# A change to a kernel

A Trainium2 kernel in raw Bass. Each change is traced through the code before it is run; then its result is given, and at the end why.

## The inputs

From the reference program:

~~~python
D_MODEL = 1024
BATCH = 1
SEQ = 512
DEPTH = 2
N_HEADS = 16
HEAD_DIM = 64
A_HEADS = 8
B_HEADS = 8
MOBA_BLOCK = 256
MOBA_TOPK = 3
MOBA_Q_CHUNK = 64
IDX_HEADS = 16
IDX_DIM = 64
DSA_TOPK_MAX = 256
DSA_Q_CHUNK = 128
DILATED_PATTERNS = ((128, 1), (512, 4), (2048, 16))
REL_BUCKETS = 32
REL_MAX_DIST = 128
D_FF = 2816
CONV_WIDTH = 3
RMS_EPS = 1e-6
DEPTH_2 = 1
CTX_LEN = 256
GRID_W = 64
BRANCH_WIDTH = 512
N_BRANCH = 3
A_KV_HEADS = 2
WINDOW = 128
B_KV_HEADS = 2
C_HEADS = 4
C_DK = 128
C_DV = 128
CHUNK = 64
BLOCK = 128
CONV_W = 3
ROPE_THETA = 10000.0
AXIS_ROPE_DIM = HEAD_DIM // 2
N_MOD = 6
EPS = 1e-6
NEG_BIG = -1e30
PROJ_SIZES = (A_HEADS * HEAD_DIM, A_KV_HEADS * HEAD_DIM, A_KV_HEADS * HEAD_DIM,
              B_HEADS * HEAD_DIM, B_KV_HEADS * HEAD_DIM, B_KV_HEADS * HEAD_DIM,
              C_HEADS * C_DK, C_HEADS * C_DK, C_HEADS * C_DK, C_HEADS * C_DV, C_HEADS * C_DV,
              N_BRANCH * D_MODEL)
PROJ_WIDTH = sum(PROJ_SIZES)
def setup_inputs(seed=0):
    out = dict(first_inputs(seed))
    for name, value in second_inputs(seed + 1).items():
        if name != "x":
            out[name + "_2"] = value
    return out
def setup_inputs(seed=0):
    import zlib
    import numpy as np
    out = dict(_drawn_inputs(seed))
    spreads = {}
    factors = {'idx_k_norm': 4.696,
     'attn_norm': 2.96,
     'final_norm': 2.809,
     'ctx_2': 4.4,
     'b_mod_2': 2.826,
     'norm_mix_2': 7.284,
     'norm_ffn_2': 9.971,
     'sink_a_2': 8.0,
     'qn_b_2': 8.0,
     'kn_b_2': 8.0,
     'gn_c_2': 8.0,
     'b_dw_2': 23.633}
    for name, (base, spread) in spreads.items():
        noise = np.random.default_rng([zlib.crc32(name.encode()), seed]).standard_normal(out[name].shape)
        drawn = base * np.exp(spread * noise) if base else spread * noise
        out[name] = jnp.asarray(drawn.astype(out[name].dtype))
    for name, factor in factors.items():
        out[name] = (out[name] * factor).astype(out[name].dtype)
    return out
~~~

## The kernel

This version passes the check below. Parts that the changes do not touch are left out, as marked.

~~~python
import math
from contextlib import ExitStack
import numpy as np
import concourse.bass as bass
from concourse import mybir
F = mybir.dt.float32
R = mybir.dt.float32r
U8 = mybir.dt.uint8
ALU = mybir.AluOpType
ACT = mybir.ActivationFunctionType
AX = mybir.AxisListType
S = 512
D = 1024
KD = 8
DFF = 2816
HALF = 11
# ... lines 17 to 21 left out
TOEP = 640
LEVELS = (64, 32, 16, 8, 4, 2, 1)
N_SLOT = HALF * 128
# ... lines 25 to 47 left out
        for half in range(2):
# ... lines 49 to 83 left out
    def up(self, step, by=1):
        self.n += by
        self.value[step] = self.n
        return self.sem, by
    def at(self, step):
        return self.sem, 0 if self.counting else self.value[step]
# ... lines 90 to 97 left out
        self.do, self.seen = do, {}
    def wait_ge(self, sem, value):
        if self.seen.get(id(sem), 0) < value:
            self.do.wait_ge(sem, value)
            self.seen[id(sem)] = value
def build(nc, t, out):
    ctx = ExitStack()
    with ctx:
        build_in(nc, t, out, ctx)
def build_in(nc, t, out, ctx):
    signals = []
    def signal(name):
        signals.append(Signal(ctx.enter_context(nc.semaphore(name))))
        return signals[-1]
# ... lines 112 to 115 left out
    def sb(name, shape, dt=F, at=None):
        n = int(np.prod(shape[1:])) * (1 if dt == U8 else 4)
        n = (n + 63) // 64 * 64
        if at is None:
            off = top[0]
            top[0] += n
        else:
            off = at
        assert off + n <= nc.sbuf_usable_end, (name, off + n)
        return nc.alloc_sbuf_tensor_at(name, list(shape), dt, offset=off)
    psum = ctx.enter_context(nc.psum_tensor("psum", [128, 4096], F))
    ps = [psum[:, i * 1024:i * 1024 + 1024] for i in range(4)]
    bank = [psum[:, i * 512:i * 512 + 512] for i in range(8)]
# ... lines 129 to 137 left out
    hH = sb("hH", [128, KD, S], R)
    hL = sb("hL", [128, KD, S], R)
    NR, NH = 3, 3
    ring_at = top[0]
    rawb = [sb(f"raw{i}", [128, N_SLOT]) for i in range(NR)]
    wHb = [sb(f"wH{i}", [128, N_SLOT], R) for i in range(NH)]
    wLb = [sb(f"wL{i}", [128, N_SLOT], R) for i in range(NH)]
# ... lines 145 to 147 left out
    modT = sb("modT", [128, 48, 2])
    sc1 = sb("sc1", [128, 64])
    sq = [sb(f"sq{i}", [128, S]) for i in range(2)]
    rs = sb("rs", [128, S])
    hf = [sb(f"hf{i}", [128, S]) for i in range(2)]
    eps_t = sb("eps_t", [128, 1])
    mn = sb("mn", [128, 16, 4])
    den = sb("den", [128, 16, 4])
    ssum = sb("ssum", [128, S])
    mark1 = top[0]
# ... lines 158 to 184 left out
    cbc1 = sb("cbc1", [128, D])
    ctx_at = top[0]
    mjunk = sb("mjunk", [128, D])
    ctxT = sb("ctxT", [128, KD, CTX], at=ctx_at)
    sq_eps = sb("sq_eps", [128, S], at=ctx_at)
    top[0] = ctx_at + 8192
    cbc = [sb("cbc0", [128, D]), cbc1]
# ... lines 192 to 197 stand in the diff
    hcH = sb("hcH", [128, KD, CTX], R, at=hc_at)
    hcL = sb("hcL", [128, KD, CTX], R, at=hc_at + 8192)
    top[0] = mark1
# ... lines 201 to 254 left out
    mH = sb("mH", [128, KD, S], R)
    mLs = [sb(f"mL{k}", [128, S], R) for k in range(7)] + [sb("mL7", [128, S], R, at=hc_at + 8192)]
# ... lines 257 to 266 left out
    def C(name, a=0, b=None):
        lo, hi = CN[name]
        return cn[:, lo + a:(hi if b is None else lo + b)]
# ... lines 270 to 279 left out
    w_hi, w_lo, gemm = signal("w_hi"), signal("w_lo"), signal("gemm")
    ev_a, ev_v = signal("ev_a"), signal("ev_v")
    eps_s, x_s, sq_s, ss_v, ss_p, tot = (signal(x) for x in ("eps_s", "x_s", "sq_s", "ss_v", "ss_p", "tot"))
    rs_ln, rs_s, hf_s, hh_s, hs_s, hl_v, hl_p = (
        signal(x) for x in ("rs_ln", "rs_s", "hf_s", "hh_s", "hs_s", "hl_v", "hl_p"))
    tab, tab_v = signal("tab"), signal("tab_v")
    ik_sq, ik_mm, ik_ln, ik_rs, ik_k, ik_t, ik_w = (
        signal(x) for x in ("ik_sq", "ik_mm", "ik_ln", "ik_rs", "ik_k", "ik_t", "ik_w"))
# ... lines 288 to 294 left out
    cv_a, cv_v, sg_a, sg_p, gh_s, gl_s = (signal(x) for x in ("cv_a", "cv_v", "sg_a", "sg_p", "gh_s", "gl_s"))
    sg2, sgv = signal("sg2"), signal("sgv")
    d_c, mo_c, mo_v = several("d_c", 2), signal("mo_c"), signal("mo_v")
    bl, rr_mm, rr_a = signal("bl"), signal("rr_mm"), signal("rr_a")
    rp_mm, rp_u, rp_c, rp_d = (signal(x) for x in ("rp_mm", "rp_u", "rp_c", "rp_d"))
    hn_s, hn_mm, hn_ln, hn_rs, hn_x = (signal(x) for x in ("hn_s", "hn_mm", "hn_ln", "hn_rs", "hn_x"))
    t6_mm, t6_c = signal("t6_mm"), signal("t6_c")
    g_k, g_fa, g_fv, g_fe, g_lt, g_lh, g_ll = (signal("g_" + x) for x in ("k", "fa", "fv", "fe", "lt", "lh", "ll"))
    g_kt, g_cu, g_e, g_kd, g_dc, g_E, g_kv, g_st = (
# ... lines 304 to 309 stand in the diff
    units = weight_units()
    at = {u: n for n, u in enumerate(units)}
# ... lines 312 to 319 stand in the diff
    def low_at(n):
        return w_lo.at(n)
    def sp_raw(sp, n):
        if n < len(units):
            if n >= NR:
                sp.wait_ge(*low_at(n - NR))
            sp.do.dma_start(flat_of(rawb, n), t[units[n][0]][units[n][1]]).then_inc(*d_raw[n % NR].up(n, 16))
# ... lines 327 to 333 stand in the diff
        if n < len(units):
            ve.wait_ge(*w_hi.at(n))
            ve.do.tensor_tensor(flat_of(wLb, n), flat_of(rawb, n), flat_of(wHb, n).bitcast(F),
                                ALU.subtract).then_inc(*w_lo.up(n))
    def pe_steps(pe, n, parts, group):
        H, L, kt = tiles_of(wHb, n), tiles_of(wLb, n), size(n)[0]
        pe.wait_ge(*low_at(n))
        for k in range(kt):
            for high, low, o, ready in parts:
# ... lines 343 to 345 left out
                ins = pe.do.matmul(o, L[:, k, :], high(k), start=False, stop=k == kt - 1)
            if k == kt - 1:
                ins.then_inc(*gemm.up(n))
            if k % group == group - 1:
                yield
    def pe_unit(pe, n, *parts):
        for _ in pe_steps(pe, n, parts, size(n)[0]):
            pass
    def tiles(z):
# ... lines 355 to 361 stand in the diff
        return high, low, o, ready
    def c_part(pe, o):
        high, low, ready = norm_ready(pe, "ctx", (hcH, hcL))
        return high, low, o, ready
    def ac_square(ac, z, k, x):
        dst = ssum if k == 0 else sq[k % 2]
        if k >= 3:
            ac.wait_ge(*(ss_v if z == "attn0" else ss_p).at((z, k - 2)))
        ac.do.activation(dst[:, :x.shape[1]], x, ACT.Square).then_inc(*sq_s.up((z, k)))
    def add_square(lane, own, z, k, n):
        lane.wait_ge(*sq_s.at((z, k)))
        if k > 1:
            lane.wait_ge(*own.at((z, k - 1)))
        lane.do.tensor_tensor(ssum[:, :n], ssum[:, :n], sq[k % 2][:, :n], ALU.add).then_inc(*own.up((z, k)))
    def pe_total(pe, z, n):
        pe.wait_ge(*(ss_v if z == "attn0" else ss_p).at((z, 5)))
        pe.do.matmul(bank[7][:, :n], C("ones"), ssum[:, :n], start=True, stop=False)
        pe.wait_ge(*sq_s.at((z, 6)))
        pe.do.matmul(bank[7][:, :n], C("ones"), sq[0][:, :n], start=False, stop=False)
        pe.wait_ge(*sq_s.at((z, 7)))
        pe.do.matmul(bank[7][:, :n], C("ones"), sq[1][:, :n], start=False, stop=True).then_inc(*tot.up(z))
    def ac_scale(ac, z, n, to=rs):
        ac.wait_ge(*tot.at(z))
        ac.wait_ge(*eps_s.at(0))
        ac.do.activation(to[:, :n], bank[7][:, :n], ACT.Ln, scale=1.0 / D,
# ... lines 387 to 426 stand in the diff
        ve.wait_ge(*hh_s.at((z, k)))
        ve.do.scalar_tensor_tensor(hL[:, k, :], xt(k), M(z, k, k + 1), hH[:, k, :].bitcast(F), ALU.mult,
                                   ALU.subtract).then_inc(*hl_v.up((z, k)))
    def pe_factor(pe, layer):
        pe.wait_ge(*rs_s.at(f"attn{layer}"))
        for i in range(4):
            ins = pe.do.transpose(bank[7][:, i * 16:i * 16 + 16], rs[0:16, i * 128:i * 128 + 128],
                                  C("ident", 0, 16)[0:16, :])
# ... lines 435 to 440 left out
    def xt(k):
        return XT[:, k, :]
# ... lines 443 to 500 left out
        def __init__(self, layer, u, name, index, kind, c, half=0):
# ... lines 502 to 524 left out
    def layer_order(a):
        if a.layer == 1:
            out_ = [("ticks", 24)]
            per = [(3, 3)] * 28 + [(2, 2)] * 6 + [(0, 0)]
            last = 8 + 32
        else:
# ... lines 531 to 534 left out
            last = 2 + 32
# ... lines 536 to 540 left out
        for what, n in layer_order(a):
# ... lines 542 to 554 left out
    def pe_fill(pe, layer):
# ... lines 556 to 560 left out
        def mixed(half):
            def ready(k):
                pe.wait_ge(*at_low.at((attn[layer].key, 4 * half + k)))
            return lambda k: mixH[:, 4 * half + k, :], lambda k: mixL[:, 4 * half + k, :], ready
        for x in fill[layer]:
# ... lines 566 to 569 left out
            if x.kind == "wo":
                high, low, ready = mixed(x.half)
                part = (high, low, x.bank, ready)
            else:
                part = h_part(pe, f"attn{layer}", x.bank[0:16, :] if x.kind == "wi" else x.bank)
# ... lines 575 to 589 left out
    def ac_fill(ac, layer):
        def turn(x):
# ... lines 592 to 595 left out
            for b in range(4):
                ins = ac.do.activation(vR[:, x.c % 3, b, :], x.bank[:, b * 128:b * 128 + 128], ACT.Identity,
                                       scale=rsT[:, b, 0:1])
# ... lines 599 to 739 left out
    def ac_index(ac, n):
        W = index_item(n)[2]
# ... lines 742 to 744 left out
        ac.do.activation(rl[:, n % 2, :, :W], ps[2 + n % 2].rearrange("p (u n) -> p u n", u=2)[:, :, :W], ACT.Relu,
                         scale=0.125).then_inc(*sc_rl.up(n))
# ... lines 747 to 780 left out
    def wide_parts(s, u):
        g, _, i = wide_at(s)
# ... lines 783 to 871 left out
    def ac_wide(ac):
        for s in range(wide_n + 2):
            if s < wide_n:
                g, c, i = wide_at(s)
                lo, hi = g, 1 + wide_width(s)
                for u in range(2):
                    h = 8 * g + 2 * c + u
                    ac.wait_ge(*at_m.at(("wide", s, u)))
                    ac.do.activation(SP[:, s % 2, u, lo:hi], SP[:, s % 2, u, lo:hi], ACT.Exp, scale=-1.0,
                                     bias=mn[:, h:h + 1, i], accum_out=den[:, h:h + 1, i]).then_inc(*at_x.up(("wide", s, u)))
# ... lines 882 to 891 left out
            if s >= 2 and (s - 2) % 4 == 3:
                q = s - 2
                g, c, _ = wide_at(q)
# ... lines 895 to 900 left out
    def ve_wide(ve):
        for s in range(wide_n + 2):
            if s < wide_n:
                g, c, i = wide_at(s)
                W = wide_width(s)
# ... lines 906 to 911 left out
                for u in range(2):
# ... lines 913 to 916 left out
                    bias = nothing[:, 0:1].to_broadcast([128, W]) if g else band[:, 128:640] if i == 0 else band[:, 0:W]
# ... lines 918 to 921 left out
            if s < wide_n:
                g, c, i = wide_at(s)
                W = wide_width(s)
# ... lines 925 to 938 left out
        for n, _ in enumerate(steps):
# ... lines 940 to 948 left out
    def pe_pairs(pe, a):
        for s in range(35):
            if s < 32:
                p, i = s // 4, s % 4
                W = 128 * (i + 1)
# ... lines 954 to 988 left out
    def ac_pairs(ac, a):
        for s in range(35):
            if s < 32:
                p, i = s // 4, s % 4
                W = 128 * (i + 1)
# ... lines 994 to 1019 left out
    def ve_pairs(ve, a, bias):
        for s in range(35):
# ... lines 1022 to 1025 left out
            if s < 32:
                p, i = s // 4, s % 4
                W = 128 * (i + 1)
# ... lines 1029 to 1052 left out
    def sp_toeplitz(sp, a, p):
        for h in (2 * p, 2 * p + 1):
# ... lines 1055 to 1063 left out
            src = bass.AP(t["toep"].tensor, (rows_of(a) + h) * TOEP, [[1, 128], [1, 512]])
# ... lines 1065 to 1074 left out
    def ve_toeplitz(ve, a):
        def bias(h, i, s, u):
# ... lines 1077 to 1082 left out
    def po_masked(po, a):
        steps = [s for s in range(32) if is_masked(a, s)]
        for k, s in enumerate(steps):
            i = s % 4
            W = 128 * (i + 1)
            for u in range(2):
# ... lines 1089 to 1092 left out
                    po.wait_ge(*at_m.at((a.key, steps[k - 1], u)))
                else:
                    po.wait_ge(*(ik_mm.at(0), tot.at("attn0"))[u])
# ... lines 1096 to 1102 stand in the diff
    def x_before(key, m):
        mix = {"dn0": ("wo0", 1), "dn1": ("wo1", 1), "dn2": "wout"}
        if key == "wout":
            return d_back[m // 2].at(0)
        if key[1]:
            return x_s.at(((key[0], 0), m))
        if key[0] == "wo0":
            return d_x[m // 2].at(0)
        return x_s.at(((("dn0", 1) if key[0] == "wo1" else mix[key[0]]), m))
    def ve_add(ve, key, m, b, n):
        ve.wait_ge(*gemm.at(n))
        ve.wait_ge(*x_before(key, m))
        ve.do.tensor_tensor(xt(m), b, xt(m), ALU.add).then_inc(*x_s.up((key, m)))
    def po_squares(po, z, m, n=S):
# ... lines 1117 to 1129 left out
    def ve_mods(ve, layer, these):
        for u in these:
            W_ = mbuf[u % 4]
            ve.wait_ge(*d_mod[u % 4].at(u))
            for r_ in range(mod_rows(u)):
                ve.wait_ge(*mo_c.at((layer, r_)))
                last = r_ == mod_rows(u) - 1
# ... lines 1137 to 1150 left out
    def sp_mod_c(sp, layer, r_):
        src = bass.AP(t["cvec"].tensor, r_ * D, [[0, 128], [1, D]])
# ... lines 1153 to 1156 left out
    normed = {0: "ffn0", 1: "ffn1", 2: "ffn2"}
    onward = {0: "attn1", 1: "end1", 2: "final"}
    last_mix = (at["wo0", 15], at["wo1", 15], at["wout", 7])
    def ffn_free(lane, layer):
        if layer == 0:
            lane.wait_ge(*gemm.at(at["wo0", 15]))
# ... lines 1163 to 1165 left out
        elif layer == 1:
            lane.wait_ge(*gemm.at(at["wo1", 15]))
            lane.wait_ge(*at_pv.at(("C1", 7)))
            lane.wait_ge(*at_low.at(("C1", 7)))
        else:
            lane.wait_ge(*gemm.at(at["wout", 7]))
            lane.wait_ge(*m_l.at(7))
            lane.wait_ge(*x_s.at(("wout", 7)))
    def pe_ffn(pe, layer):
        up, down, z = f"up{layer}", f"dn{layer}", normed[layer]
# ... lines 1176 to 1194 stand in the diff
                        pe.wait_ge(*x_s.at(((f"wo{layer}", 1), 7)))
                    pe_unit(pe, at[up, u], h_part(pe, z, bank[b]))
                    if layer < 2 and n == 0 and what == "v":
                        pe_total(pe, z, S)
            def ready(k, half=half):
                pe.wait_ge(*gl_s.at((layer, half, k)))
            for m in range(8):
                if m >= 3:
                    pe.wait_ge(*x_s.at(((down, half), m - 3)))
                elif half == 1:
                    pe.wait_ge(*x_s.at(((down, 0), (6, 7, 5)[m])))
                else:
                    pe.wait_ge(*(x_s.at(("wout", (6, 7, 5)[m])) if layer == 2 else at_low.at((attn[layer].key, 7))))
# ... lines 1208 to 1221 left out
                if layer == 1 and half == 0 and m == 4:
                    pe.wait_ge(*rs_ln.at("ffn1"))
                    pe_total(pe, "ctx", CTX)
    def pe_end_sums(pe):
        pe.wait_ge(*rs_ln.at("ctx"))
        pe.wait_ge(*ss_p.at(("end1", 5)))
        pe.do.matmul(bank[7], C("ones"), ssum[:], start=True, stop=False)
        pe.wait_ge(*sq_s.at(("end1", 6)))
        pe.do.matmul(bank[7], C("ones"), sq[0][:], start=False, stop=False)
        pe.wait_ge(*x_s.at((("dn1", 1), 5)))
        pe.wait_ge(*sgv.at("eps"))
        pe.do.matmul(bank[6], C("ones"), ssum_g[:], start=True, stop=False)
    def pe_last_sums(pe):
        pe.wait_ge(*sg2.at(7))
        pe.do.matmul(bank[6], C("ones"), hf[0][:], start=False, stop=False)
        pe.wait_ge(*sg2.at("eps"))
# ... lines 1238 to 1255 stand in the diff
                n = half * HALF + j
                q = j % 2
                for what, u, b, dst in (("v", n, q, cv), ("g", 22 + n, 2 + q, cg_)):
                    ac_high(ac, at[up, u] + 3)
                    if layer < 2:
                        ac.wait_ge(*up_s.at((layer, n, what)))
                    else:
                        ac.wait_ge(*gemm.at(at[up, u]))
# ... lines 1264 to 1269 left out
                    ac.do.activation(dst[q][:], bank[b] if layer == 2 else scaled[what][:], ACT.Identity, scale=M(cw, j0 * 44 + u, j0 * 44 + u + 1),
                                     bias=M(cb, u, u + 1)).then_inc(*cv_a.up((layer, n, what)))
# ... lines 1272 to 1290 left out
            for m in range(8):
# ... lines 1292 to 1295 left out
                if half == 1:
                    ac.wait_ge(*x_s.at(((down, 1), m)))
                    if layer == 1:
                        gain = M("final", m, m + 1)
# ... lines 1300 to 1308 left out
                        if m == 7:
                            ac.wait_ge(*hl_v.at(("ctx", 7)))
                            ac.do.activation(sq_eps[:], xt(m), ACT.Square, scale=math.sqrt(EPS)).then_inc(*sg2.up("eps"))
                    if m == 0:
                        ac_last_total(ac, onward[layer])
                    if layer == 0:
                        ac.wait_ge(*gemm.at(at["up0", 43]))
                        ac_gain(ac, "attn1", m)
                    ac_square(ac, onward[layer], m, xt(m))
                    if m == 7:
                        ac_high(ac, at[down, 15] + 3)
                    if layer == 1 and m < 4:
                        ffn1_hidden_done(ac)
                        for k in (2 * m, 2 * m + 1):
# ... lines 1323 to 1342 stand in the diff
                q = j % 2
                for what, u, b, dst in (("v", n, q, cv), ("g", 22 + n, 2 + q, cg_)):
                    d, of_ = dst[q], bank[b]
                    if layer < 2:
                        of_ = scaled[what]
                        ve.wait_ge(*gemm.at(at[up, u]))
                        if n:
                            ve.wait_ge(*cv_v.at((layer, n - 1, what)))
                        ve.do.tensor_tensor(of_[:], bank[b], rs[:], ALU.mult).then_inc(*up_s.up((layer, n, what)))
# ... lines 1352 to 1393 left out
    def ffn1_hidden_done(lane):
        lane.wait_ge(*gl_s.at((1, 1, HALF - 1)))
    def ve_context(ve, m):
        if m == 0:
            ffn1_hidden_done(ve)
            ve.wait_ge(*mod_last(23))
            ve.do.scalar_tensor_tensor(gc, modT[:, 8:16, 1], 1.0, M("mix2"), ALU.add, ALU.mult).then_inc(*bl.up("gc"))
            ve.wait_ge(*bl.at("gc"))
            ve.wait_ge(*rs_s.at("ctx"))
        for k in (2 * m, 2 * m + 1):
            if k >= 2:
                ve.wait_ge(*hl_v.at(("ctx", k - 2)))
            ve.do.scalar_tensor_tensor(hx[k % 2][:], ctxT[:, k, :], gc[:, k:k + 1], rc[:], ALU.mult,
                                       ALU.mult).then_inc(*hf_s.up(("ctx", k)))
        for k in (2 * m, 2 * m + 1):
# ... lines 1409 to 1419 stand in the diff
            for j in range(HALF):
                n, q = half * HALF + j, j % 2
                po.wait_ge(*sg_a.at((layer, n)))
                po.wait_ge(*cv_v.at((layer, n, "v")))
                po.do.tensor_tensor(sg[q][:], sg[q][:], cv[q][:], ALU.mult).then_inc(*sg_p.up((layer, n)))
                po.wait_ge(*gh_s.at((layer, n)))
                po.do.tensor_tensor(gL[:, j, :], sg[q][:], gH[:, j, :].bitcast(F),
                                    ALU.subtract).then_inc(*gl_s.up((layer, half, j)))
            for m in range(8):
                if half == 1:
                    po_squares(po, onward[layer], m)
                elif layer == 1:
                    po_squares(po, "ctx", m, CTX)
    def sp_ffn(sp, layer):
        up, down = f"up{layer}", f"dn{layer}"
# ... lines 1435 to 1441 left out
        for half in range(2):
# ... lines 1443 to 1469 left out
    gm, gc, gf = sc1[:, 8:16], sc1[:, 16:24], sc1[:, 24:32]
# ... lines 1471 to 1493 left out
    def pe_rope(pe, key):
        src = rope_source(pe, key)
# ... lines 1496 to 1505 left out
    def po_rope(po, key):
        src, dst = rope_source(po, key), rope_to(key)
# ... lines 1508 to 1520 left out
    def ac_head_square(ac, key):
        src, _, _, squares, _, _ = head_rows(key)
        ac.do.activation(squares, src, ACT.Square).then_inc(*hn_s.up(key))
    def pe_head_sum(pe, key):
        _, _, _, squares, _, b = head_rows(key)
        pe.wait_ge(*hn_s.at(key))
        pe.do.matmul(b, C("blk"), squares, start=True, stop=True).then_inc(*hn_mm.up(key))
    def ac_head_log(ac, key):
        _, _, _, _, factor, b = head_rows(key)
        ac.wait_ge(*hn_mm.at(key))
        ac.do.activation(factor, b, ACT.Ln, scale=1.0 / 64, bias=eps_t[:, 0:1]).then_inc(*hn_ln.up(key))
    def ac_head_factor(ac, key):
        factor = head_rows(key)[4]
        ac.wait_ge(*hn_ln.at(key))
        ac.do.activation(factor, factor, ACT.Exp, scale=-0.5).then_inc(*hn_rs.up(key))
    def ve_head(ve, key):
        src, _, gain, _, factor, _ = head_rows(key)
# ... lines 1538 to 1544 stand in the diff
        pe.do.matmul(o, H[:, k, :], high(k), start=k == 0, stop=False)
        pe.do.matmul(o, H[:, k, :], low(k), start=False, stop=False)
# ... lines 1547 to 1552 stand in the diff
        ins.then_inc(*t6_mm.up(key))
    def ve_turn6(ve, key, dst, b0, b1):
        ve.wait_ge(*t6_mm.at(key))
        ve.do.tensor_copy(dst[0], b3(bank[b0][:, 0:384], 3)).then_inc(*t6_c.up((key, 0)))
        ve.do.tensor_copy(dst[1], b3(bank[b1][:, 0:384], 3)).then_inc(*t6_c.up((key, 1)))
    def pe_block2(pe):
        ns = [unit2(*x) for x in front2]
        pe.wait_ge(*up_s.at((1, 21, "g")))
        for i, n in enumerate(ns):
            pe.wait_ge(*low_at(n))
            if i == 2:
                pe.wait_ge(*x_s.at((("dn1", 1), 7)))
# ... lines 1565 to 1568 left out
        for slot in range(KD + 4):
# ... lines 1570 to 1574 left out
        for k, _ in enumerate(pe_steps(pe, unit2("v", 1, 0), [h_part(pe, "mix2", bank[0]), c_part(pe, bank[1][:, :CTX])], 1)):
# ... lines 1576 to 1585 left out
        for k, _ in enumerate(pe_steps(pe, unit2("q", 0, 0), [h_part(pe, "mix2", bank[6])], 1)):
# ... lines 1587 to 1590 left out
        for k, _ in enumerate(pe_steps(pe, unit2("q", 0, 1), [h_part(pe, "mix2", bank[0])], 1)):
# ... lines 1592 to 1595 left out
        for k, _ in enumerate(pe_steps(pe, unit2("q", 0, 2), [h_part(pe, "mix2", bank[2])], 1)):
# ... lines 1597 to 1601 left out
        for k, _ in enumerate(pe_steps(pe, unit2("q", 0, 3), [h_part(pe, "mix2", bank[1])], 1)):
# ... lines 1603 to 1621 left out
        ac.do.activation(qtmp[c], bank[b], ACT.Copy, scale=(-0.125, 1.0)[g]).then_inc(*ev_a.up(n))
# ... lines 1623 to 1655 left out
        ve.do.scalar_tensor_tensor(gf, modT[:, 32:40, 0], 1.0, M("ffn2"), ALU.add, ALU.mult).then_inc(*bl.up("gf"))
        ve.do.tensor_scalar(sc1[:, 32:33], M("qn"), -0.125, None, ALU.mult).then_inc(*bl.up("qn"))
        ve.wait_ge(*bl.at("gm"))
        ve.do.tensor_tensor(sc1[:, 48:56], gm, M("final"), ALU.mult).then_inc(*bl.up("gmf"))
# ... lines 1660 to 1699 left out
            ve.do.scalar_tensor_tensor(xt(k), xt(k), M("final", k, k + 1), rs[:], ALU.mult,
                                       ALU.mult).then_inc(*x_s.up(("fin1", k)))
# ... lines 1702 to 1815 left out
        return ev_a.at(n if what in "qsg" else (n, "ctx"))
# ... lines 1817 to 1820 left out
        for n, what in fill_units(h):
# ... lines 1822 to 1837 left out
        for n, what in fill_units(h):
# ... lines 1839 to 1865 left out
        for n, what in fill_units(h):
# ... lines 1867 to 1875 left out
        for _ in range(n):
# ... lines 1877 to 2199 left out
        for n, _ in fill_units(0)[-3:]:
# ... lines 2201 to 2204 left out
    def pe_merge(pe):
        for n, (m, br) in enumerate(MERGE):
            z = n % 2
            def ready(k, br=br):
                pe.wait_ge(*y_lv.at(4 * br + k))
# ... lines 2210 to 2216 left out
            else:
                pe.wait_ge(*g_E.at((3, 1, 1, 3)))
            pe_unit(pe, at["wbr", 8 * br + m], (lambda k, br=br: yH(4 * br + k),
# ... lines 2220 to 2231 stand in the diff
            ac_split(ac, c)
        ac_tail(ac, 3)
        for n, (m, br) in enumerate(MERGE):
# ... lines 2235 to 2238 left out
            if n >= N_EARLY:
                ac_high(ac, at[gate_unit(n)] + 3)
                ac.wait_ge(*gemm.at(at[gate_unit(n)]))
# ... lines 2242 to 2244 left out
            elif n >= 8:
                ac_sigmoid(ac, n)
            ac_high(ac, at["wbr", 8 * br + m] + 3)
# ... lines 2248 to 2259 stand in the diff
            ve_split(ve, c)
        ve_tail(ve, 3)
        for n, (m, br) in enumerate(MERGE):
# ... lines 2263 to 2265 left out
            if n >= N_EARLY:
                ve_low(ve, at[gate_unit(n)] + 3)
            ve_low(ve, at["wbr", 8 * br + m] + 3)
            ve.wait_ge(*gemm.at(at["wbr", 8 * br + m]))
            ve.wait_ge(*m_g.at((m, br)))
            if br == 0:
                if m >= 2:
                    ve.wait_ge(*m_h.at(m - 2))
                    ve.wait_ge(*m_l.at(m - 2))
                to = acc[j]
            else:
                users = [x for i, x in enumerate(MERGE) if i < n and i % 2 == z and x[1]]
                if users:
                    ve.wait_ge(*m_p.at(users[-1]))
# ... lines 2280 to 2292 stand in the diff
            j = m % 2
            if br:
                po.wait_ge(*m_v.at((m, br)))
                if br == 2:
                    po.wait_ge(*m_p.at((m, 1)))
                po.do.tensor_tensor(acc[j][:], acc[j][:], tmp[n % 2][:], ALU.add).then_inc(*m_p.up((m, br)))
            if br == 2:
                po.wait_ge(*m_h.at(m))
                po.wait_ge(*m_p.at((m, 2)))
# ... lines 2302 to 2308 stand in the diff
            if n >= N_EARLY:
                sp_raw(sp, at[gate_unit(n)] + 6)
            sp_raw(sp, at["wbr", 8 * br + m] + 6)
# ... lines 2312 to 2317 left out
    def shift_f(k):
        return modT[:, 24 + k, 0:1]
# ... lines 2320 to 2331 left out
    def scalar_program(ac):
        ac_begin(ac)
        follow(E0, ac_fill(ac, 0), ac_pairs(ac, E0), lambda n: ac_index(ac, n))
        ac_ffn(ac, 0)
        ac_second(ac)
        follow(C1, ac_fill(ac, 1), ac_pairs(ac, C1))
        ac_ffn(ac, 1)
        ac_block2(ac)
        gens = {}
# ... lines 2341 to 2347 stand in the diff
        follow(E0, ve_fill(ve, 0), ve_pairs(ve, E0, ve_toeplitz(ve, E0)), lambda n: ve_index(ve, n), ve_keep(ve))
        ve_ffn(ve, 0)
        follow(C1, ve_fill(ve, 1), ve_pairs(ve, C1, ve_toeplitz(ve, C1)))
        ve_ffn(ve, 1)
        ve_block2(ve)
        ve.do.memset(nothing[:], 0.0).then_inc(*bl.up("nothing"))
        ve.wait_ge(*bl.at("nothing"))
        gens = {}
# ... lines 2356 to 2362 stand in the diff
            ve.do.scalar_tensor_tensor(xt(k), xt(k), M("final2", k, k + 1), rs[:], ALU.mult,
                                       ALU.mult).then_inc(*fin_s.up(k))
    def pool_program(po):
        po_masked(po, E0)
        for m in range(8):
            po_squares(po, "ffn0", m)
        po_ffn(po, 0)
        for m in range(8):
            po_squares(po, "ffn1", m)
        po_ffn(po, 1)
# ... lines 2373 to 2379 stand in the diff
        sp_ffn(sp, 0)
        follow(C1, sp_fill(sp, 1), sp_tiles(sp, C1))
        sp_ffn(sp, 1)
        sp_block2(sp)
        for n, _ in fill_units(0)[:-3]:
# ... lines 2385 to 2388 left out
        for k in range(KD):
            sp.wait_ge(*fin_s.at(k))
            sp.do.dma_start(out[:, k, :], xt(k)).then_inc(*d_out.up(k, 16))
        sp.wait_ge(*d_out.at(KD - 1))
# ... lines 2393 to 2399 left out
    def _(e):
        sync_program(Lane(e))
    @blk.tensor
    def _(e):
        tensor_program(Lane(e))
    @blk.vector
    def _(e):
        vector_program(Lane(e))
    @blk.scalar
    def _(e):
        scalar_program(Lane(e))
    @blk.gpsimd
    def _(e):
# ... lines 2413 to 2434 left out
        up = tt_ >= mid
# ... lines 2436 to 2520 left out
def kernel(**inputs):
# ... lines 2522 to 2528 left out
    t["toep"] = nc.dram_tensor("toep", (32, TOEP), F, kind="Internal").ap()
# ... lines 2530 to 2534 left out
~~~

## The check

Each version is built for the chip and then run in the instruction-level simulator with its race detector on. The run must end, and the outputs must be finite and agree with the reference within bounds. A version can fail by a data race, a semaphore race, a deadlock, NaN or inf, wrong values, a read of memory that it has not written, or a refusal by the build. The simulator fills memory that was never written with NaN and refuses most reads of bytes that still belong to an earlier tile.

## Change 1, to the kernel above

~~~diff
--- before.py
+++ after.py
@@ -192,6 +192,8 @@
     mbuf = [sb(f"mbuf{i}", [128, D]) for i in range(4)]
     rc = sb("rc", [128, CTX])
     hx = [sb(f"hx{i}", [128, CTX]) for i in range(2)]
+    wHx, wLx = [[sb(f"w{x}x{i}", [128, D], R, at=mark1 + HALF * S * 4 + 6144 + 4096 * (2 * i + (x == "L")))
+                 for i in range(2)] for x in "HL"]
     ssum_g = hf[1]
     scaled = {"v": hf[0], "g": hf[1]}
     hc_at = mark1 + 2 * HALF * S * 4
@@ -304,6 +306,7 @@
         signal("g_" + x) for x in ("kt", "cu", "e", "kd", "dc", "E", "kv", "st"))
     g_zi, g_zm, g_cp, g_qa, g_w1, g_w2, g_pm, g_o = (
         signal("g_" + x) for x in ("zi", "zm", "cp", "qa", "w1", "w2", "pm", "o"))
+    wo_a = signal("wo_a")
     g_ty, g_tz = signal("g_ty"), signal("g_tz")
     y_h, y_lv, y_lp, m_g, m_v, m_p, m_h, m_l, fin_s = (
         signal(x) for x in ("y_h", "y_lv", "y_lp", "m_g", "m_v", "m_p", "m_h", "m_l", "fin_s"))
@@ -312,8 +315,13 @@
     def size(n):
         name = units[n][0]
         return KTS[name], (16 if name == "wi" else 128)
+    apart = {at["up2", 22]: 0, at["up2", 1]: 1}
     def flat_of(buf, n):
         kt, nc_ = size(n)
+        if n in apart and buf is wHb:
+            return wHx[apart[n]][:]
+        if n in apart and buf is wLb:
+            return wLx[apart[n]][:]
         return buf[n % 3][:, :kt * nc_]
     def tiles_of(buf, n):
         return flat_of(buf, n).rearrange("p (k c) -> p k c", k=size(n)[0])
@@ -327,7 +335,9 @@
     def ac_high(ac, n):
         if n < len(units):
             ac.wait_ge(*d_raw[n % NR].at(n))
-            if n >= NH:
+            if n in apart:
+                ac.wait_ge(*gemm.at(at["wout", 0]))
+            elif n >= NH:
                 ac.wait_ge(*gemm.at(n - NH))
             ac.do.activation(flat_of(wHb, n), flat_of(rawb, n), ACT.Copy).then_inc(*w_hi.up(n))
     def ve_low(ve, n):
@@ -355,7 +365,7 @@
         return lambda k: z[:, k, :]
     def norm_ready(pe, z, split):
         def ready(k):
-            pe.wait_ge(*(hl_p if k % 2 and z == "ffn2" else hl_v).at((z, k)))
+            pe.wait_ge(*hl_v.at((z, k, 1) if z == "ffn2" else (z, k)))
         return tiles(split[0]), tiles(split[1]), ready
     def h_part(pe, z, o):
         high, low, ready = norm_ready(pe, z, (hH, hL))
@@ -387,40 +397,39 @@
                          bias=eps_t[:, 0:1]).then_inc(*rs_ln.up(z))
         ac.wait_ge(*rs_ln.at(z))
         ac.do.activation(to[:, :n], to[:, :n], ACT.Exp, scale=-0.5).then_inc(*rs_s.up(z))
-    def ve_norm(ve, z, n, src, gain, scale, dH, dL, ready, shift=None):
-        for k in range(KD):
-            h = hf[k % 2][:, :n]
-            ready(k)
-            if k >= 2 and k % 2:
-                ve.wait_ge(*hl_p.at((z, k - 2)))
-            elif k >= 2:
-                ve.wait_ge(*hl_v.at((z, k - 2)))
-            ve.do.scalar_tensor_tensor(h, src(k), gain(k), scale, ALU.mult, ALU.mult).then_inc(*hf_s.up((z, k)))
-            if k % 2 == 0:
-                ve.wait_ge(*hh_s.at((z, k)))
-                if shift is None:
-                    ve.do.tensor_tensor(dL(k), h, dH(k).bitcast(F), ALU.subtract).then_inc(*hl_v.up((z, k)))
-                else:
-                    ve.do.scalar_tensor_tensor(dL(k), h, shift(k), dH(k).bitcast(F), ALU.add,
-                                               ALU.subtract).then_inc(*hl_v.up((z, k)))
-    def ac_norm(ac, z, n, dH, shift=None):
-        for k in range(KD):
-            h = hf[k % 2][:, :n]
-            ac.wait_ge(*hf_s.at((z, k)))
-            if shift is None:
-                ac.do.activation(dH(k), h, ACT.Copy).then_inc(*hh_s.up((z, k)))
-                continue
-            ac.do.activation(dH(k), h, ACT.Identity, bias=shift(k)).then_inc(*hh_s.up((z, k)))
-            if k % 2:
-                ac.wait_ge(*hh_s.at((z, k)))
-                ac.do.activation(h, h, ACT.Identity, bias=shift(k)).then_inc(*hs_s.up((z, k)))
-    def po_norm(po, z, n, dH, dL, shift=None):
-        for k in range(1, KD, 2):
-            if shift is None:
-                po.wait_ge(*hh_s.at((z, k)))
-            else:
-                po.wait_ge(*hs_s.at((z, k)))
-            po.do.tensor_tensor(dL(k), hf[k % 2][:, :n], dH(k).bitcast(F), ALU.subtract).then_inc(*hl_p.up((z, k)))
+    def tokens(t):
+        return slice(256 * t, 256 * t + 256)
+    def ac_half_square(ac, z, k, t):
+        ac.wait_ge(*ss_p.at((z, k - 2)))
+        ac.do.activation(sq[k % 2][:, tokens(t)], xt(k)[:, tokens(t)], ACT.Square).then_inc(*sq_s.up((z, k, t)))
+    def pe_half_total(pe, z, k, t):
+        if k == 6:
+            pe.wait_ge(*ss_p.at((z, 5)))
+            pe.do.matmul(bank[7][:, tokens(t)], C("ones"), ssum[:, tokens(t)], start=True, stop=False)
+        pe.wait_ge(*sq_s.at((z, k, t)))
+        ins = pe.do.matmul(bank[7][:, tokens(t)], C("ones"), sq[k % 2][:, tokens(t)], start=False, stop=k == 7)
+        if k == 7:
+            ins.then_inc(*tot.up((z, t)))
+    def ac_half_scale(ac, z, t):
+        ac.wait_ge(*tot.at((z, t)))
+        ac.wait_ge(*eps_s.at(0))
+        ac.do.activation(rs[:, tokens(t)], bank[7][:, tokens(t)], ACT.Ln, scale=1.0 / D,
+                         bias=eps_t[:, 0:1]).then_inc(*rs_ln.up((z, t)))
+        ac.wait_ge(*rs_ln.at((z, t)))
+        ac.do.activation(rs[:, tokens(t)], rs[:, tokens(t)], ACT.Exp, scale=-0.5).then_inc(*rs_s.up((z, t)))
+    def ve_half_norm(ve, k, t):
+        if k >= 2:
+            ve.wait_ge(*hl_v.at(("ffn2", k - 2, t)))
+        ve.do.scalar_tensor_tensor(hf[k % 2][:, tokens(t)], xt(k)[:, tokens(t)], gf[:, k:k + 1], rs[:, tokens(t)], ALU.mult,
+                                   ALU.mult).then_inc(*hf_s.up(("ffn2", k, t)))
+    def ac_half_high(ac, k, t):
+        ac.wait_ge(*hf_s.at(("ffn2", k, t)))
+        ac.do.activation(hH[:, k, tokens(t)], hf[k % 2][:, tokens(t)], ACT.Identity,
+                         bias=shift_f(k)).then_inc(*hh_s.up(("ffn2", k, t)))
+    def ve_half_low(ve, k, t):
+        ve.wait_ge(*hh_s.at(("ffn2", k, t)))
+        ve.do.scalar_tensor_tensor(hL[:, k, tokens(t)], hf[k % 2][:, tokens(t)], shift_f(k),
+                                   hH[:, k, tokens(t)].bitcast(F), ALU.add, ALU.subtract).then_inc(*hl_v.up(("ffn2", k, t)))
     def ac_gain(ac, z, k):
         ac.do.activation(hH[:, k, :], xt(k), ACT.Identity, scale=M(z, k, k + 1)).then_inc(*hh_s.up((z, k)))
     def ve_gain(ve, z, k):
@@ -1096,7 +1105,8 @@
                 po.do.tensor_tensor(sq[u][:, :W], tm[h % 4][:, 384 - 128 * i:512], sco[i][:],
                                     ALU.add).then_inc(*at_bz.up((a.key, s, u)))
     def ac_last_total(ac, z):
-        ac.wait_ge(*tot.at({"ffn0": "attn0", "attn1": "ffn0", "ffn1": "attn1", "ctx": "ffn1", "end1": "ctx", "final": "ffn2"}[z]))
+        ac.wait_ge(*tot.at({"ffn0": "attn0", "attn1": "ffn0", "ffn1": "attn1", "ctx": "ffn1", "end1": "ctx",
+                            "final": ("ffn2", 1)}[z]))
         if z == "ffn0":
             ac.wait_ge(*at_m.at(("E0", 31, 1)))
             ac.wait_ge(*ik_k.at(0))
@@ -1176,19 +1186,20 @@
         if layer < 2:
             pe.wait_ge(*at_low.at((attn[layer].key, 7)))
         else:
-            pe.wait_ge(*g_E.at((3, 1, 1, 3)))
-            pe_total(pe, z, S)
+            pe_first_units(pe)
         for half in range(2):
             for j in range(HALF):
                 n = half * HALF + j
                 for what, u, b in (("v", n, j % 2), ("g", 22 + n, 2 + j % 2)):
+                    if layer == 2 and (n, what) in first_units:
+                        continue
                     read = cv_v if layer == 2 else up_s
                     if j >= 2:
                         pe.wait_ge(*read.at((layer, n - 2, what)))
                     elif half == 1:
                         pe.wait_ge(*read.at((layer, (10, 9)[j], what)))
                     elif layer == 2:
-                        ffn2_banks(pe)
+                        pe.wait_ge(*x_s.at(("wout", 7)))
                     elif what == "v":
                         pe.wait_ge(*at_m.at((attn[layer].key, 31, 1)))
                     else:
@@ -1238,18 +1249,44 @@
         pe.do.matmul(bank[6], C("ones"), sq_eps[:], start=False, stop=True).then_inc(*rr_mm.up(0))
         pe.wait_ge(*sq_s.at(("end1", 7)))
         pe.do.matmul(bank[7], C("ones"), sq[1][:], start=False, stop=True).then_inc(*tot.up("end1"))
-    def ffn2_banks(pe):
+    first_units = {(0, "v"): 0, (0, "g"): 2, (1, "v"): 1}
+    def pe_first_units(pe):
         pe.wait_ge(*m_v.at((7, 2)))
-        pe.wait_ge(*hn_ln.at(("t", 3)))
-    def ac_ffn(ac, layer, shift=None):
+        ns = [(at["up2", n if what == "v" else 22 + n], b) for (n, what), b in first_units.items()]
+        def part(b, t):
+            return (lambda k: hH[:, k, tokens(t)], lambda k: hL[:, k, tokens(t)], bank[b][:, tokens(t)],
+                    lambda k: pe.wait_ge(*hl_v.at(("ffn2", k, t))))
+        for n, _ in ns:
+            pe.wait_ge(*low_at(n))
+        for k in range(KD):
+            for n, b in ns:
+                pe_tile(pe, n, part(b, 0), k)
+            if k == 2:
+                pe_half_total(pe, "ffn2", 6, 1)
+                pe_half_total(pe, "ffn2", 7, 1)
+        for slot in range(KD + 4):
+            for i, (n, b) in enumerate(ns):
+                if 0 <= slot - 2 * i < KD:
+                    k = slot - 2 * i
+                    pe_tile(pe, n, part(b, 1), k, k == KD - 1)
+    def ac_ffn(ac, layer):
         up, down, z = f"up{layer}", f"dn{layer}", normed[layer]
         cw, cb = small[layer]
-        ac_scale(ac, z, S)
         if layer < 2:
+            ac_scale(ac, z, S)
             ffn_free(ac, layer)
         else:
-            ac.wait_ge(*gemm.at(last_mix[layer]))
-            ac_norm(ac, z, S, tiles(hH), shift)
+            ac_half_scale(ac, z, 0)
+            ac.wait_ge(*x_s.at(("wout", 6)))
+            ac_half_square(ac, z, 6, 1)
+            for k in range(KD):
+                ac_half_high(ac, k, 0)
+                if k == 2:
+                    ac.wait_ge(*x_s.at(("wout", 7)))
+                    ac_half_square(ac, z, 7, 1)
+            ac_half_scale(ac, z, 1)
+            for k in range(KD):
+                ac_half_high(ac, k, 1)
         j0 = (TAPS2 if layer == 2 else TAPS1)[0][1]
         for half in range(2):
             for j in range(HALF):
@@ -1323,20 +1360,24 @@
                             ac.wait_ge(*hf_s.at(("ctx", k)))
                             ac.do.activation(hcH[:, k, :], hx[k % 2][:], ACT.Identity,
                                              bias=shift_c(k)).then_inc(*hh_s.up(("ctx", k)))
-    def ve_ffn(ve, layer, gain=None, shift=None, scale=None):
+    def ve_ffn(ve, layer, scale=None):
         up, down, z = f"up{layer}", f"dn{layer}", normed[layer]
         cw = small[layer][0]
         taps = (TAPS2 if layer == 2 else TAPS1)[1:]
-        mix = (("wo0", 1), ("wo1", 1), "wout")[layer]
-        def ready(k):
-            ve.wait_ge(*x_s.at((mix, k)))
         if layer < 2:
             ffn_free(ve, layer)
-        ve.wait_ge(*rs_s.at(z))
-        if layer == 2:
-            ve.wait_ge(*gemm.at(last_mix[layer]))
+            ve.wait_ge(*rs_s.at(z))
+        else:
             ve.wait_ge(*m_p.at((7, 2)))
-            ve_norm(ve, z, S, xt, gain, rs[:], tiles(hH), tiles(hL), ready, shift)
+            for t in range(2):
+                ve.wait_ge(*rs_s.at((z, t)))
+                for k in range(KD):
+                    ve_half_norm(ve, k, t)
+                    if k:
+                        ve_half_low(ve, k - 1, t)
+                    if t == 0 and k == 1:
+                        ve_wout_half(ve, 7, 1)
+                ve_half_low(ve, KD - 1, t)
         for half in range(2):
             for j in range(HALF):
                 n = half * HALF + j
@@ -1409,11 +1450,9 @@
             ve.wait_ge(*hh_s.at(("ctx", k)))
             ve.do.scalar_tensor_tensor(hcL[:, k, :], hx[k % 2][:], shift_c(k), hcH[:, k, :].bitcast(F), ALU.add,
                                        ALU.subtract).then_inc(*hl_v.up(("ctx", k)))
-    def po_ffn(po, layer, shift=None):
-        up, down, z = f"up{layer}", f"dn{layer}", normed[layer]
+    def po_ffn(po, layer):
         if layer == 2:
-            po.wait_ge(*gemm.at(last_mix[layer]))
-            po_norm(po, z, S, tiles(hH), tiles(hL), shift)
+            po.wait_ge(*hl_v.at(("ffn2", KD - 1, 1)))
         else:
             ffn_free(po, layer)
         for half in range(2):
@@ -1538,7 +1577,7 @@
         ve.wait_ge(*hn_rs.at(key))
         ve.wait_ge(*bl.at("qn"))
         ve.do.scalar_tensor_tensor(src, src, gain, factor, ALU.mult, ALU.mult).then_inc(*hn_x.up(key))
-    def pe_tile(pe, n, part, k, last=False):
+    def pe_tile(pe, n, part, k, last=False, tell=None):
         high, low, o, ready = part
         H, L = tiles_of(wHb, n), tiles_of(wLb, n)
         ready(k)
@@ -1547,6 +1586,8 @@
         ins = pe.do.matmul(o, L[:, k, :], high(k), start=False, stop=k == KD - 1)
         if last:
             ins.then_inc(*gemm.up(n))
+        elif tell:
+            ins.then_inc(*tell)
     def pe_turn6(pe, key, src, b0, b1):
         for c in range(6):
             ins = pe.do.transpose(b128((b0, b1)[c // 3], c % 3), src[:, c * 128:c * 128 + 128], ident)
@@ -2220,12 +2261,29 @@
                                                 lambda k, br=br: yL[:, 4 * br + k, :], bank[6 + z], ready))
             if n == 0:
                 pe_tail(pe, 3)
-        for m in range(8):
+        for m in range(6):
             if m >= 3:
                 pe.wait_ge(*x_s.at(("wout", m - 3)))
             elif m == 2:
                 pe.wait_ge(*m_v.at((6, 2)))
             pe_unit(pe, at["wout", m], (tiles(mH), lambda k: mLs[k][:], bank[4 + m % 3], lambda k: pe.wait_ge(*m_l.at(k))))
+        for t in range(2):
+            for m in (6, 7):
+                n = at["wout", m]
+                if t == 0:
+                    pe.wait_ge(*low_at(n))
+                    pe.wait_ge(*x_s.at(("wout", m - 3)))
+                elif m == 6:
+                    pe.wait_ge(*x_s.at(("wout", 5)))
+                    pe_half_total(pe, "ffn2", 6, 0)
+                else:
+                    pe.wait_ge(*hn_ln.at(("t", 3)))
+                part = (lambda k, t=t: mH[:, k, tokens(t)], lambda k, t=t: mLs[k][:, tokens(t)],
+                        bank[wout_banks[m, t]][:, tokens(t)], lambda k: pe.wait_ge(*m_l.at(k)))
+                for k in range(KD):
+                    pe_tile(pe, n, part, k, t == 1 and k == KD - 1, wo_a.up(m) if t == 0 and k == KD - 1 else None)
+                    if (t, m, k) == (1, 6, 4):
+                        pe_half_total(pe, "ffn2", 7, 0)
     def ac_merge(ac):
         ac_tail_square(ac, 3)
         for c in range(8, 11):
@@ -2248,12 +2306,17 @@
             if br == 2:
                 ac.wait_ge(*m_p.at((m, 2)))
                 ac.do.activation(mH[:, m, :], acc[m % 2][:], ACT.Copy).then_inc(*m_h.up(m))
-        for m in range(8):
+        ac.do.preload_act_table_set("natural_log")
+        for m in range(6):
             ac_high(ac, at["wout", m] + 3)
             ac.wait_ge(*x_s.at(("wout", m)))
             if m == 0:
                 ac.wait_ge(*m_v.at((7, 2)))
             ac_square(ac, "ffn2", m, xt(m))
+        for m in (6, 7):
+            ac_high(ac, at["wout", m] + 3)
+            ac.wait_ge(*x_s.at(("wout", m, 0)))
+            ac_half_square(ac, "ffn2", m, 0)
     def ve_merge(ve):
         ve.wait_ge(*g_o.at(3))
         for c in range(8, 11):
@@ -2280,13 +2343,25 @@
                 to = tmp[z]
             gate = gate_at(n) if n < N_EARLY else gt[z][:]
             ve.do.tensor_tensor(to[:], bank[6 + z], gate, ALU.mult).then_inc(*m_v.up((m, br)))
-        for m in range(8):
+        for m in range(6):
             n = at["wout", m]
-            ve_low(ve, n + 3)
             ve.wait_ge(*gemm.at(n))
             ve.wait_ge(*x_before("wout", m))
             ve.do.scalar_tensor_tensor(xt(m), bank[4 + m % 3], modT[:, 16 + m, 0:1], xt(m), ALU.mult,
                                        ALU.add).then_inc(*x_s.up(("wout", m)))
+            ve_low(ve, n + 3)
+        ve_wout_half(ve, 6, 0)
+        ve_low(ve, at["wout", 6] + 3)
+        ve_wout_half(ve, 7, 0)
+        ve_low(ve, at["wout", 7] + 3)
+        ve_wout_half(ve, 6, 1)
+    wout_banks = {(6, 0): 4, (7, 0): 5, (6, 1): 6, (7, 1): 3}
+    def ve_wout_half(ve, m, t):
+        ve.wait_ge(*(gemm.at(at["wout", m]) if t else wo_a.at(m)))
+        ve.wait_ge(*x_before("wout", m))
+        x_ = xt(m)[:, tokens(t)]
+        ve.do.scalar_tensor_tensor(x_, bank[wout_banks[m, t]][:, tokens(t)], modT[:, 16 + m, 0:1], x_, ALU.mult,
+                                   ALU.add).then_inc(*x_s.up(("wout", m) if t else ("wout", m, 0)))
     def po_merge(po):
         po_tail(po, 3)
         for n, (m, br) in enumerate(MERGE):
@@ -2302,7 +2377,7 @@
                 if m == 7:
                     po.wait_ge(*m_v.at(MERGE[8]))
                 po.do.tensor_tensor(mLs[m][:], acc[j][:], mH[:, m, :].bitcast(F), ALU.subtract).then_inc(*m_l.up(m))
-        for m in range(8):
+        for m in range(6):
             po_squares(po, "ffn2", m)
     def sp_merge(sp):
         for n, (m, br) in enumerate(MERGE):
@@ -2341,7 +2416,7 @@
         beside(ac_wide(ac), lambda: ticks(gens, ac_heads, ac, 0, 1))
         ac_recurrence(ac, gens)
         ac_merge(ac)
-        ac_ffn(ac, 2, shift_f)
+        ac_ffn(ac, 2)
         ac_scale(ac, "final", S)
     def vector_program(ve):
         ve_begin(ve)
@@ -2356,7 +2431,7 @@
         beside(ve_wide(ve), lambda: ticks(gens, ve_heads, ve, 0, 1))
         ve_recurrence(ve, gens)
         ve_merge(ve)
-        ve_ffn(ve, 2, lambda k: gf[:, k:k + 1], shift_f, lambda m: modT[:, 40 + m, 0:1])
+        ve_ffn(ve, 2, lambda m: modT[:, 40 + m, 0:1])
         ve.wait_ge(*rs_s.at("final"))
         for k in range(KD):
             ve.wait_ge(*x_s.at((("dn2", 1), k)))
@@ -2373,7 +2448,7 @@
         po_block2(po)
         po_recurrence(po)
         po_merge(po)
-        po_ffn(po, 2, shift_f)
+        po_ffn(po, 2)
     def sync_program(sp):
         sp_begin(sp)
         follow(E0, sp_fill(sp, 0), sp_tiles(sp, E0))
~~~

### Trace

1. The hunks in order:
- New views `wHx`, `wLx`: four tiles of 4096 bytes inside the `gL` byte range.
- New signal `wo_a`.
- `apart`: up2 units 22 and 1 take their high/low weights from `wHx`/`wLx`, and `ac_high` waits for `gemm` of wout 0 on them.
- `norm_ready`: key `(z, k, 1)` for ffn2.
- `ve_norm`, `ac_norm`, `po_norm` go; half-width helpers arrive (`sq`, `rs`, `hf`, `hH`, `hL`, bank 7).
- `ac_last_total`: key `("ffn2", 1)`.
- `pe_ffn`: `pe_first_units` on banks 0, 2, 1; loop skips them; unit (1,"g") waits `x_s` wout 7.
- `ac_ffn`, `ve_ffn`, `po_ffn`: new layer 2 prologues.
- `pe_tile` gets `tell`.
- The merge's wout 6 and 7 split into token halves on banks 4, 5, 6, 3; `po_squares` stops at m=5; a table preload is added.
- Callers lose arguments.

2. Addresses. HALF*S*4 = 22528. The new tiles start at mark1+28672 and end at mark1+28672+16384 = mark1+45056, which equals `hc_at`. They meet neither `mLs[7]` at `hc_at + 8192` nor `hcH`. If `gL` is the second 22528-byte block, 6144 bytes are j = 0, 1, 2, so the tiles cover j = 3 to 10. The first `gL` write there needs `gh_s` of n=3, which follows gemm of up2 unit 3, issued after all three first units. The Trainium skill states that matmuls start and complete in program order, so those reads are over. The merge layout (lines 201 to 254) is left out. The write waits for `gemm.at(at["wout", 0])`, and wout 0 reads `m_l` 0 to 7, so the branch sums are finished by then. Whether `mH` or `mLs[0..6]` lie there is not printed.

3. Ring slots. Let N be wout 7, so up2 0, 22, 1, 23 are N+1 to N+4, given the pairing implied by the `+3` calls. N+1 uses slot (N+1)%3 and `ac_high` waits for gemm(N-2), wout 5, which is called at m=5. N+2 and N+3 are apart. N+4 waits gemm(N+1), the same slot. N+5 waits gemm(N+2), later than wout 6, the slot's true last reader. `ve_low` waits `w_hi`, so it inherits these orders. Raw slots are unchanged: `buf is wHb` excludes `rawb`. Width 1024 equals 8*128. No overwrite.

4. PE on wout. m=0..5 use banks 4,5,6,4,5,6. Then (6,0) on bank 4 waits x_s wout 3 and (7,0) on bank 5 waits wout 4. (6,1) on bank 6 waits wout 5; (7,1) on bank 3 waits `hn_ln.at(("t", 3))`. Each bank's former reader is waited for. Might bank 3 still be read by a gate in the merge? By then `pe_half_total(…, 6, 0)` has waited `sq_s`, and ScalarE issues that square only after `m_v.at((7, 2))` and its own earlier gate work. Bank 7 of the last merge product is freed by the `ss_p` 5 wait in the same call, since ScalarE's squares come after `m_v.at((7, 2))`.

5. Accumulation bits. `start=True` on `bank[7][:, tokens(1)]` clears the written bits of the whole bank in the quadrants. The tokens(0) group ended with k=7,t=0 inside wout 6,t=1, so nothing is still open, and the data stays. In `pe_first_units` all eight t=0 tiles in banks 0, 2, 1 finish before the first t=1 tile with start. wout halves lie in different banks. The sums survive.

6. Bank 7 collision? PE's t=1 total waits `sq_s` of (6,1). ScalarE issues that square after `ac_half_scale(ac, z, 0)`, whose Exp waited `rs_ln`, so the Ln read is complete. Then `ac_half_scale` 1 waits `tot.at((z, 1))`. Closed.

7. Vector order in the merge. After m=5: half (6,0) waits `wo_a` = 1, low(N+2), half (7,0) waits `wo_a` = 2, low(N+3), half (6,1) waits gemm wout 6. PE needs low(wout 7) for `wo_a` 2, given at m=4. Low(N+2) needs ScalarE's high, which needs raw data, wout 0, x_s wout 5 and, for square 5, ss_p 3. Low(N+3) needs ScalarE past the (6,0) square: x_s (wout,6,0) and ss_p 4, both earlier. PE inside (6,1) needs sq_s (7,0), which needs x_s (wout,7,0), placed before low(N+3). No cycle.

8. Ffn2 prologue. Vector: rs_s 0, norm 0, norm 1, low 0, half (7,1), norm 2. Half (7,1) waits gemm wout 7, which PE reaches with no further Vector input. ScalarE: scale 0, x_s wout 6, square (6,1), highs 0,1,2, then x_s wout 7, square (7,1), highs 3 to 7, scale 1. PE: lows of N+1..N+3 (all issued before half (6,1)), t=0 tiles 0,1,2, then both t=1 totals. PE's k=2 tile needs low 2, issued after norm 3, and norm 3 needs hl_v 1. ScalarE's high 2 precedes its wait, and x_s wout 7 precedes norm 2 on Vector, so all pass. Totals yield tot 1, rs_s 1, then t=1 norms. Last trip: low(7,1) is the call after the loop. No deadlock.

9. Same-engine reads. The Trainium skill warns that a Vector read after a Vector write needs a semaphore. The old `ready(k)` wait on `x_s` is gone. Is `xt(6)` tokens 0 safe at norm? rs_s 0 follows tot 0, which follows sq_s (7,0), which follows x_s (wout,7,0), later on Vector than every earlier x update. For t=1, rs_s 1 follows x_s wout 7. `hf` at k waits hl_v k-2 and the low waited hh_s, so both readers are done; the low's read of `hf` is ordered through hf_s and hh_s. Closed.

10. `sq` and `ssum`. The (6,t) squares wait ss_p 4 and write disjoint halves of `sq[0]`; (7,t) wait ss_p 5 for `sq[1]`. `ssum` is complete at 5, which `po_squares` over m=0..5 still provides. The next overwrite, "final" m=0, waits `tot.at(("ffn2", 1))`, after the last PE read. `rs` at "final" follows ScalarE's own wait on all `hf_s`.

11. Dropped gemm(last_mix) waits. `hH`, `hL`, `hf` are allocated below mark1, apart from `mH`. Their PE readers in the merge precede wout 0, covered by rs_s 0. Pool now waits `hl_v` (7,1), which follows PE's t=1 totals (through rs_s), and those follow wout 7. ScalarE's first `cv` write waits gemm of up2 0, later than wout 7. `mH` bytes are free.

12. Counts and keys. gemm is raised in order wout 6, wout 7 (t=1), then N+1 (slot 7), N+2 (slot 9), N+3 (slot 11). x_s order is (6,0), (7,0), 6, 7, all from Vector. Unit (1,"g") on bank 3 waits x_s wout 7, its reader. `h_part` asks `(z, k, 1)`, which implies t=0. `gf`, `shift_f`, `first_units`, `wout_banks` are bound before any program runs. `preload_act_table_set("natural_log")` rests on a builder method not printed elsewhere; the Trainium skill does not say. Hidden uses of removed keys cannot be seen.

13. Weighing. No printed line leads to a fault. The riskiest new accesses are the `wHx` writes while wout is still running; they are closed by `ac.wait_ge(*gemm.at(at["wout", 0]))` and, on the far side, by `gh_s` ahead of `gL` j=3. What remains is the unseen merge layout and the preload call. The forecast is a pass.

Verdict before the run: it passes the check (chance of passing: 83 in 100).

### Result

The version passed the check. It also gave the right result on a Trainium2 chip.

## Why change 1 passed

A near version failed with a data race:

~~~text
RaceCondition: Single-core race (core 0)
WRITE(XT_49) without proper synchronization with prior op READ(XT_49) which is Activation instruction #1391, but this WRITE is only synchronized with Activation instructions through #1388.
Prior Instruction I-21165 : ACT Activation out=[dt.float32@sq0_65_set+256:[[512, 128], [1, 256]]] in=[dt.float32@XT_49_set+3328:[[4096, 128], [1, 256]], 0, 1, 0] func=ActivationFunctionType.Square  update:S[sq_s]++1
[cut]
~~~

From that version to this one (the hunks that bear on the fault; 5 others are left out):

~~~diff
--- before.py
+++ after.py
@@ -1278,4 +1278,5 @@
         else:
             ac_half_scale(ac, z, 0)
+            ac.wait_ge(*x_s.at(("wout", 6)))
             ac_half_square(ac, z, 6, 1)
             for k in range(KD):
~~~

The easiest place to break is the token half of `xt(6)` that Vector updates late. `ve_wout_half(ve, 6, 1)` may start once `gemm` of wout 6 is raised. `tot` for `("ffn2", 0)` is raised inside that same PE unit, after `k` = 4, so it can release `ac_half_scale(ac, z, 0)` before Vector has updated tokens 256 to 511. The next instruction on ScalarE squares exactly those tokens. Its `ss_p` wait, for square 4, says nothing of them. What orders the pair is `ac.wait_ge(*x_s.at(("wout", 6)))`.

The near version lacks that line. Its message names a Square into `sq0_65_set+256`, reading `XT_49_set+3328`; 6*512 + 256 = 3328, so this is `ac_half_square(ac, z, 6, 1)`. The WRITE is not named and is likely `ve_wout_half(ve, 6, 1)`. Counting back from #1391 through Exp and Ln puts #1388 at the square of (7, 0), likely the last one Vector is ordered behind, through PE.

The rule is that a read on one engine and a write on another need a semaphore; it comes from the message, and the Trainium skill says engines synchronize only through semaphores. Without the wait the sum could take `xt(6)` before its wout update; that outcome on a chip is not run.

The trace in hindsight. The forecast was right. Step 6 gives a wrong reason: for `k == 6`, `pe_half_total` issues its first matmul into bank 7, with `start=True`, before it waits for `sq_s`, so the square of (6, 1) does not hold that write back. What does is the t=0 tile at `k` = 2 just before it: its `hl_v` wait follows `rs_s` of half 0, and so the Ln read of bank 7. The step's conclusion stands. Recounted: the new tiles end at 28672 + 16384 = 45056 = 2 * 22528; 6144 bytes are three `gL` rows; the first units finish in slots 7, 9 and 11.

The deciding wait appears only in step 8, "x_s wout 6, square (6,1)", as part of the deadlock check. Step 9 tests the norm's reads of `xt`, and no step tests the squares' reads, so the near version's race was not closed explicitly. Step 13 ranked the `wHx` writes above it.

Steps 2 (merge layout), 3 (unit order), 12 (hidden uses of removed keys) and 13 rested on left-out lines or a guess. The pass settles, for this kernel, the overlap doubt, the hidden keys and `preload_act_table_set`; the chip result was right too.

To carry over. When a full-width update is split into halves whose order is interleaved with a reduction, check for each half's reader on another engine that its own wait names or implies the write of that same half; here a total of the first half proves nothing about the second.
